# Attention, spatial gating, mLSTM and squared-ReLU MLP layers over 512 tokens

A Trainium2 kernel in Tile, and a series of changes to it. Each change is traced through the code, then its result is given.

The kernel runs two mixing layers, each followed by an MLP, on 512 tokens held as four blocks of 128. `w_fetch` loads each weight block by DMA and splits it into a high part `hi` and a low part `lo`, and `mm3` adds three of the four products of two such split operands in one PSUM bank. The eight PSUM banks are shared by tags `A` (2 slots), `B` (3), `C` (2) and `O` (1). ScalarE and VectorE evacuate the banks, while GpSimd takes powers, most memsets and some SBUF-only elementwise work. Tile derives all semaphores and slot releases from the reads and writes of each tile, so data dependences and slot counts order the engines.

## The inputs

The reference program's inputs, by name, type and shape:

~~~text
x: float32 [1, 512, 1024]
mix_norm_g: float32 [2, 1024]
mlp_norm_g: float32 [2, 1024]
mlp_w1: float32 [2, 1024, 4096]
mlp_w2: float32 [2, 4096, 1024]
ev_w_in: float32 [1, 1024, 2560]
ev_w_out: float32 [1, 1024, 1024]
sg_ln_g: float32 [1, 512]
sg_ln_b: float32 [1, 512]
sg_w: float32 [1, 8, 128, 128]
sg_b: float32 [1, 8, 128]
sb_q_norm_g: float32 [1, 64]
sb_k_norm_g: float32 [1, 64]
od_w_in: float32 [1, 1024, 3080]
od_conv_w: float32 [1, 4, 1024]
od_conv_b: float32 [1, 1024]
od_i_b: float32 [1, 4]
od_f_b: float32 [1, 4]
od_out_norm_g: float32 [1, 1024]
od_w_out: float32 [1, 1024, 1024]
~~~

## The kernel

This version passes the check below.

~~~python
import itertools
from contextlib import ExitStack
import numpy as np
import concourse.bacc as bacc
import concourse.bass as bass
import concourse.tile as tile
from concourse import mybir
from concourse.bass_utils import run_bass_kernel_spmd
from concourse.masks import make_identity
F32 = mybir.dt.float32
F32R = mybir.dt.float32r
BF16 = mybir.dt.bfloat16
AF = mybir.ActivationFunctionType
ALU = mybir.AluOpType
AX = mybir.AxisListType
P = 128
T = 512
NT = 4
D = 1024
KT = 8
EPS = 1e-6
NEG = -1e30
PC = {}
_o = 0
for _n, _w in (("mixg0", 8), ("qng", 1), ("kng", 1),
               ("ong", 8), ("convw", 32), ("convb", 8), ("sgb", 8)):
    PC[_n] = (_o, _o + _w)
    _o += _w
PCOLS = _o
def _col(v):
    return np.ascontiguousarray(v.reshape(-1, P).T)
def prepare(i):
    f = lambda n: np.asarray(i[n])
    x = f("x")[0]
    hu = []
    def act_cols(w, c0, width):
        per = 1024 // width
        t = w[:, c0:c0 + width].reshape(KT // per, per, P, width)
        for a in range(KT // per):
            hu.append(t[a].transpose(1, 0, 2).reshape(P, 1024))
    def stat_cols(w, c0):
        hu.append(w[:, c0:c0 + P].reshape(KT, P, P).transpose(1, 0, 2).reshape(P, 1024))
    def rows(w):
        for a in range(w.shape[0] // P):
            hu.append(w[a * P:(a + 1) * P])
    def mlp(l):
        w1, w2 = f("mlp_w1")[l], f("mlp_w2")[l]
        for g in range(8):
            for ft in range(4):
                stat_cols(w1, (4 * g + ft) * P)
            rows(w2[g * 512:(g + 1) * 512])
    ew, ow = f("ev_w_in")[0], f("od_w_in")[0]
    for c0 in (512, 0, 1536, 1024, 2048):
        act_cols(ew, c0, 512)
    rows(f("ev_w_out")[0])
    mlp(0)
    for h in range(4):
        if h != 1:
            act_cols(ow, 1024 + 256 * max(h, 1), 256)
        act_cols(ow, 2048 + 256 * h, 256)
        stat_cols(ow, 128 * h)
        stat_cols(ow, 512 + 128 * h)
    rows(f("od_w_out")[0])
    mlp(1)
    par = np.zeros((P, PCOLS), np.float32)
    def put(n, a):
        par[:a.shape[0], PC[n][0]:PC[n][1]] = a
    put("mixg0", _col(f("mix_norm_g")[0]))
    put("qng", np.tile(f("sb_q_norm_g")[0], 2)[:, None])
    put("kng", np.tile(f("sb_k_norm_g")[0], 2)[:, None])
    put("ong", _col(f("od_out_norm_g")[0]))
    put("convw", f("od_conv_w")[0].reshape(4, 8, P).transpose(2, 1, 0).reshape(P, 32))
    put("convb", _col(f("od_conv_b")[0]))
    put("sgb", f("sg_b")[0].T)
    v0 = np.concatenate([ow[:, 1024:1280], ow[:, 3072:3080]], 1)
    v0 = v0.reshape(2, 4, P, 264).transpose(0, 2, 1, 3).reshape(2, P, 1056)
    gains = [f("mlp_norm_g")[0], f("mix_norm_g")[1], f("mlp_norm_g")[1]]
    grow = np.stack([np.broadcast_to(g, (P, D)) for g in gains])
    gbias = np.broadcast_to(np.concatenate([f("od_i_b")[0], f("od_f_b")[0]]), (P, 8))
    sgw = f("sg_w")[0].transpose(2, 0, 1).reshape(P, 8 * P)
    lngb = np.stack([np.broadcast_to(f("sg_ln_g")[0], (P, 512)), np.broadcast_to(f("sg_ln_b")[0], (P, 512))], 1)
    s = np.arange(P)
    cm = np.zeros((P, 3 * P), np.float32)
    cm[:, 0:P] = np.where(s[None, :] < s[:, None], 0.0, NEG)
    cm[:, P:2 * P] = np.where(s[None, :] >= s[:, None], 0.0, NEG)
    cm[:, 2 * P:3 * P] = (s[None, :] >= s[:, None])
    return {
        "x": np.ascontiguousarray(x.reshape(NT, P, D)),
        "xT": np.ascontiguousarray(x.T.reshape(KT, P, NT, P).transpose(2, 1, 0, 3)),
        "wall": np.stack(hu),
        "par": par, "wv0": np.ascontiguousarray(v0), "grow": np.ascontiguousarray(grow), "gbias": np.ascontiguousarray(gbias), "sgw": np.ascontiguousarray(sgw), "lngb": np.ascontiguousarray(lngb), "cm": cm,
    }
def program(tc, I, O, dbg=None):
    nc = tc.nc
    with ExitStack() as ctx:
        _program(ctx, tc, nc, I, O, dbg or {})
def _program(ctx, tc, nc, I, O, dbg):
    pool = lambda n, b=1: ctx.enter_context(tc.tile_pool(name=n, bufs=b))
    act, dve, pe, gp = nc.scalar, nc.vector, nc.tensor, nc.gpsimd
    f = lambda t: t.bitcast(F32)
    const = pool("const")
    wpool = pool("w")
    xpool = pool("x")
    st = pool("st", 2)
    ps = ctx.enter_context(tc.tile_pool(name="ps", bufs=1, space=bass.MemoryType.PSUM))
    NB = {"A": 2, "B": 3, "C": 2, "O": 1}
    cnt = [0]
    def bank(tag, dt=F32):
        cnt[0] += 1
        return ps.tile([P, 512], dt, name=f"ps{tag}{cnt[0]}", tag=f"ps{tag}", bufs=NB[tag])
    def sm(w, name, bufs=4):
        cnt[0] += 1
        return st.tile([P, w], F32, name=f"{name}{cnt[0]}", tag=name, bufs=bufs)
    wall = I["wall"]
    n_hu = wall.shape[0] + 2
    V0 = 20 + 8 + 64
    wq = []
    LA = 6
    def w_fetch():
        i = len(wq)
        if i < 4:
            raw = ld.tile([P, 1024], F32, name=f"wr{i}", tag="wr0", bufs=4)
        else:
            raw = wpool.tile([P, 1056], F32, name=f"wr{i}", tag="wr", bufs=2)
        hi = wpool.tile([P, 1056], F32R, name=f"wh{i}", tag="wh", bufs=6)
        lo = wpool.tile([P, 1056], F32R, name=f"wl{i}", tag="wl", bufs=6)
        n = 1056 if 0 <= i - V0 < 2 else 1024
        src = I["wv0"][i - V0] if n == 1056 else wall[i if i < V0 else i - 2]
        nc.sync.dma_start(out=raw[:, :n], in_=src)
        act.activation(hi[:, :n], raw[:, :n], AF.Copy)
        dve.tensor_tensor(lo[:, :n], raw[:, :n], f(hi[:, :n]), op=ALU.subtract)
        wq.append((hi, lo))
    wpos = [0]
    def w_take(n):
        a = wpos[0]
        wpos[0] += n
        while len(wq) < min(n_hu, wpos[0] + LA):
            w_fetch()
        return wq[a:a + n]
    par = const.tile([P, PCOLS], F32, name="par")
    nc.sync.dma_start(out=par, in_=I["par"])
    pc = lambda n, k=0, w=1: par[:, PC[n][0] + k:PC[n][0] + k + w]
    xhi = xpool.tile([P, KT, T], F32R, name="xhi")
    xlo = xpool.tile([P, KT, T], F32R, name="xlo")
    xs = [xpool.tile([P, D], F32, name=f"xres{t}") for t in range(NT)]
    r1 = [None] * NT
    r2 = [None] * NT
    er2 = [None] * NT
    def tts(t):
        return slice(t * P, (t + 1) * P)
    def stats(t, want):
        a = sm(2, "ssq")
        for hf in range(2):
            j = junk.tile([P, 512], F32, name=f"jk{cnt[0]}_{hf}", tag="jk", bufs=1)
            act.activation(j, xs[t][:, hf * 512:(hf + 1) * 512], AF.Square, accum_out=a[:, hf:hf + 1])
        ms = sm(1, "ms")
        dve.tensor_tensor(ms, a[:, 0:1], a[:, 1:2], op=ALU.add)
        me = sm(1, "me")
        dve.tensor_scalar(me, ms, 1.0 / D, EPS, op0=ALU.mult, op1=ALU.add)
        if want == "r2":
            r = sm(1, "r2")
            dve.reciprocal(r, me)
            r2[t] = r
        else:
            r = sm(1, "r1")
            gp.tensor_tensor(r, me, nhalf[:, 0:1], op=ALU.pow)
            r1[t] = r
            if want == "r1e":
                e = sm(1, "er2")
                dve.tensor_scalar(e, me, EPS, None, op0=ALU.mult)
                er2[t] = e
    def split_scaled(dhi, dlo, src, g):
        act.activation(dhi, src, AF.Copy, scale=g)
        dve.scalar_tensor_tensor(dlo, src, g, f(dhi), op0=ALU.mult, op1=ALU.subtract)
    def split(dhi, dlo, src):
        act.activation(dhi, src, AF.Copy)
        dve.tensor_tensor(dlo, src, f(dhi), op=ALU.subtract)
    def x_transpose(t, tr, gb):
        for q in range(2):
            c = slice(q * 512, (q + 1) * 512)
            xg = tr.tile([P, 512], F32, name=f"xg{cnt[0]}", tag="xg", bufs=2)
            gp.tensor_tensor(xg, xs[t][:, c], gb[:, c], op=ALU.mult)
            b = bank("B")
            for k in range(4):
                pe.transpose(b[:, k * P:(k + 1) * P], xg[:, k * P:(k + 1) * P], ident)
            split(xhi[:, 4 * q:4 * q + 4, tts(t)], xlo[:, 4 * q:4 * q + 4, tts(t)], b.rearrange("p (k t) -> p k t", k=4))
    def mm3(out, lh, ll, rh, rl, first, last):
        pe.matmul(out, lhsT=lh, rhs=rh, start=first, stop=False)
        pe.matmul(out, lhsT=lh, rhs=rl, start=False, stop=False)
        pe.matmul(out, lhsT=ll, rhs=rh, start=False, stop=last)
    junk = pool("junk")
    nhalf = const.tile([P, 8], F32, name="nhalf")
    dve.memset(nhalf, -0.5)
    warm = sm(8, "warm")
    act.activation(warm, nhalf, AF.Gelu_apprx_tanh)
    g3 = pc("mixg0", 0, KT).unsqueeze(2).to_broadcast([P, KT, P])
    with tc.tile_pool(name="ld", bufs=1) as ld:
        xr = [ld.tile([P, KT, P], F32, name=f"xTr{t}") for t in range(NT)]
        def x_load(t, k0, k1, eng):
            v = xr[t][:, k0:k1]
            nc.sync.dma_start(out=v, in_=I["xT"][t][:, k0:k1])
            eng.tensor_tensor(v, v, g3[:, k0:k1], op=ALU.mult)
            split(xhi[:, k0:k1, tts(t)], xlo[:, k0:k1, tts(t)], v)
        x_load(0, 0, 2, dve)
        w_fetch()
        x_load(0, 2, KT, dve)
        w_fetch()
        w_fetch()
        w_fetch()
        for t in range(1, NT):
            x_load(t, 0, KT, gp)
        for t in range(NT):
            nc.sync.dma_start(out=xs[t], in_=I["x"][t])
            stats(t, "r1e")
    ident = const.tile([P, P], F32, name="ident")
    make_identity(nc, ident)
    identb = const.tile([P, P], BF16, name="identb")
    dve.tensor_copy(identb, ident)
    maskb = const.tile([P, P], BF16, name="maskb")
    tags = itertools.cycle("AAO")
    def act_chunk(hus, per, width, evac, tags=tags):
        for t in range(NT):
            b = bank(next(tags))
            for kt in range(KT):
                hi, lo = hus[kt // per]
                o = (kt % per) * width
                mm3(b[:, :width], xhi[:, kt, tts(t)], xlo[:, kt, tts(t)], hi[:, o:o + width], lo[:, o:o + width],
                    kt == 0, kt == KT - 1)
            evac(t, b[:, :width])
    def w_out(nk, hus, yh, yl):
        for t in range(NT):
            for hf in range(2):
                b = bank("A")
                for k in range(nk):
                    hi, lo = hus[k]
                    mm3(b, yh(k, t), yl(k, t), hi[:, hf * 512:(hf + 1) * 512], lo[:, hf * 512:(hf + 1) * 512],
                        k == 0, k == nk - 1)
                xv = xs[t][:, hf * 512:(hf + 1) * 512]
                dve.tensor_tensor(xv, b, xv, op=ALU.add)
            yield t
    def enter(gen, norm, want):
        with tc.tile_pool(name=f"tr{norm}", bufs=1) as tr:
            gb = tr.tile([P, D], F32, name=f"gb{norm}")
            nc.sync.dma_start(out=gb, in_=I["grow"][norm])
            def after(t):
                x_transpose(t, tr, gb)
                if want == "r1":
                    stats(t, want)
            for t in gen:
                if t:
                    after(t - 1)
            after(NT - 1)
        if want == "r2":
            for t in range(NT):
                stats(t, want)
    ev = ExitStack()
    epool = lambda n, b=1: ev.enter_context(tc.tile_pool(name=n, bufs=b))
    yap = epool("ya")
    yah = yap.tile([P, 4, T], F32R, name="yah")
    yal = yap.tile([P, 4, T], F32R, name="yal")
    with ExitStack() as gx:
        gpool = gx.enter_context(tc.tile_pool(name="gm", bufs=1))
        cm = gpool.tile([P, 3 * P], F32, name="cm")
        nc.sync.dma_start(out=cm, in_=I["cm"])
        dve.tensor_copy(maskb, cm[:, :P])
        lngb = gpool.tile([P, 2, 512], F32, name="lngb")
        nc.sync.dma_start(out=lngb, in_=I["lngb"])
        sgr = gpool.tile([P, 8 * P], F32, name="sgr")
        nc.sync.dma_start(out=sgr, in_=I["sgw"])
        sgh = gpool.tile([P, 8, P], F32R, name="sgh")
        sgl = gpool.tile([P, 8, P], F32R, name="sgl")
        s3 = sgr.rearrange("p (g t) -> p g t", g=8)
        dve.tensor_tensor(s3, s3, cm[:, 2 * P:].unsqueeze(1).to_broadcast([P, 8, P]), op=ALU.mult)
        split(sgh.rearrange("p g t -> p (g t)"), sgl.rearrange("p g t -> p (g t)"), sgr)
        vgh = gpool.tile([P, NT, 512], F32R, name="vgh")
        vgl = gpool.tile([P, NT, 512], F32R, name="vgl")
        mixed = gpool.tile([P, NT, 512], F32, name="mixed")
        def vg_evac(t, b):
            g = gpool.tile([P, 512], F32, name=f"vge{t}", tag="ge", bufs=3)
            act.activation(g, b, AF.Gelu_apprx_tanh, scale=r1[t])
            bs = sm(6, "bs")
            dve.bn_stats(bs, g)
            mv = sm(2, "mv")
            dve.bn_aggr(mv, bs)
            ve = sm(1, "ve")
            dve.tensor_scalar(ve, mv[:, 1:2], EPS, None, op0=ALU.add)
            rs = sm(1, "rs")
            gp.tensor_tensor(rs, ve, nhalf[:, 0:1], op=ALU.pow)
            dve.tensor_scalar(g, g, mv[:, 0:1], rs, op0=ALU.subtract, op1=ALU.mult)
            dve.tensor_tensor(g, g, lngb[:, 0, :], op=ALU.mult)
            dve.tensor_tensor(g, g, lngb[:, 1, :], op=ALU.add)
            split(vgh[:, t, :], vgl[:, t, :], g)
        act_chunk(w_take(4), 2, 512, vg_evac)
        def mixing():
            for gq in range(4):
                b = bank("B")
                for gi in range(2):
                    g = 2 * gq + gi
                    cs = slice(g * 64, (g + 1) * 64)
                    mm3(b[:, gi * 256:(gi + 1) * 256], sgh[:, g, :], sgl[:, g, :], vgh[:, :, cs], vgl[:, :, cs], True, True)
                for gi in range(2):
                    g = 2 * gq + gi
                    act.activation(mixed[:, :, g * 64:(g + 1) * 64],
                                   b[:, gi * 256:(gi + 1) * 256].rearrange("p (b c) -> p b c", b=NT),
                                   AF.Identity, bias=pc("sgb", g))
        def u_evac(t, b):
            g = gpool.tile([P, 512], F32, name=f"ue{t}", tag="ge", bufs=3)
            act.activation(g, b, AF.Gelu_apprx_tanh, scale=r1[t])
            if t == 0:
                mixing()
            dve.tensor_tensor(g, g, mixed[:, t, :], op=ALU.mult)
            c = bank("C")
            for k in range(4):
                pe.transpose(c[:, k * P:(k + 1) * P], g[:, k * P:(k + 1) * P], ident)
            split(yah[:, :, tts(t)], yal[:, :, tts(t)], c.rearrange("p (k t) -> p k t", k=4))
        act_chunk(w_take(4), 2, 512, u_evac)
    with ExitStack() as ax:
        ap = ax.enter_context(tc.tile_pool(name="at", bufs=1))
        qn = [ap.tile([P, 512], F32, name=f"qn{t}") for t in range(NT)]
        kn = [ap.tile([P, 1024], F32, name=f"kn{t}") for t in range(NT)]
        vc = ap.tile([P, NT, 8, 2, 64], F32R, name="vc")
        kng8 = ap.tile([P, 1], F32, name="kng8")
        dve.tensor_scalar(kng8, pc("kng"), 0.125, None, op0=ALU.mult)
        AO = (0, 512, 896, 1152)
        fl = lambda a: a[:, 0:3, :].rearrange("p k t -> p (k t)")
        ath = [fl(xhi), ap.tile([P, 1408], F32R, name="ath1")]
        atl = [fl(xlo), ap.tile([P, 1408], F32R, name="atl1")]
        def qk_evac(dst, dup):
            def ev_(t, b):
                j = junk.tile([P, 512], F32, name=f"sq{cnt[0]}", tag="jk", bufs=1)
                act.activation(j, b, AF.Square)
                ss = sm(8, "ss8")
                dve.tensor_reduce(ss, j.rearrange("p (h d) -> p h d", h=8), axis=AX.X, op=ALU.add)
                dve.tensor_scalar(ss, ss, 1.0 / 64, er2[t], op0=ALU.mult, op1=ALU.add)
                rs = sm(8, "rs8")
                gp.tensor_tensor(rs, ss, nhalf, op=ALU.pow)
                b3 = b.rearrange("p (h d) -> p h d", h=8)
                r3 = rs.unsqueeze(2).to_broadcast([P, 8, 64])
                if dup:
                    d4 = dst[t].rearrange("p (h e d) -> p h e d", h=8, e=2)
                    for e in range(2):
                        dve.tensor_tensor(d4[:, :, e, :], b3, r3, op=ALU.mult)
                else:
                    dve.tensor_tensor(dst[t].rearrange("p (h d) -> p h d", h=8), b3, r3, op=ALU.mult)
            return ev_
        act_chunk(w_take(4), 2, 512, qk_evac(kn, True))
        act_chunk(w_take(4), 2, 512, qk_evac(qn, False))
        def v_evac(t, b):
            split_scaled(vc[:, t, :, 0, :], vc[:, t, :, 1, :], b.rearrange("p (h d) -> p h d", h=8), r1[t])
        def tok_transpose(src, c0):
            c = bank("B")
            for t in range(NT):
                pe.transpose(c[:, tts(t)], src[t][:, c0:c0 + P], ident)
            return c
        qst = {}
        def head_scores(h):
            if h % 2 == 0:
                c = tok_transpose(qn, h * 64)
                for e in range(2):
                    es = slice(64 * e, 64 * e + 64)
                    qs = ap.tile([P, 512], F32R, name=f"qs{h + e}", tag="qs", bufs=3)
                    act.activation(qs[:64], c[es], AF.Copy, scale=pc("qng")[es])
                    dve.scalar_tensor_tensor(qs[64:], c[es], pc("qng")[es], f(qs[:64]), op0=ALU.mult, op1=ALU.subtract)
                    qst[h + e] = qs
            qs = qst[h]
            c = tok_transpose(kn, h * P)
            kh = ap.tile([P, 512], F32R, name=f"kh{h}", tag="kh", bufs=2)
            kl = ap.tile([P, 512], F32R, name=f"kl{h}", tag="kl", bufs=2)
            split_scaled(kh, kl, c, kng8)
            aa = [None] * NT
            z01 = None
            for tb in (3, 2, 1, 0):
                if tb > 1:
                    z = bank("B")
                else:
                    z01 = z01 if z01 is not None else bank("B")
                    z = z01[:, tb * 256:(tb + 1) * 256]
                n = P * (tb + 1)
                w = max(n, 256)
                pe.matmul(z[:, :w], lhsT=qs[:, tts(tb)], rhs=kh[:, :w], start=True, stop=False)
                pe.matmul(z[:, n - P:n], lhsT=identb, rhs=maskb[:, :P], start=False, stop=False)
                pe.matmul(z[:, :w], lhsT=qs[:, tts(tb)], rhs=kl[:, :w], start=False, stop=True)
                m = ap.tile([P, n], F32, name=f"m{h}_{tb}", tag=f"m{tb}", bufs=1)
                a = ap.tile([P, n], F32, name=f"a{h}_{tb}", tag=f"a{tb}", bufs=2)
                act.activation(m, z[:, :n], AF.Sigmoid, scale=-1.0)
                act.activation(a, z[:, :n], AF.Sigmoid)
                dve.tensor_tensor_scan(m[:, ::-1], m[:, ::-1], ones.to_broadcast([P, n]), 1.0,
                                       op0=ALU.mult, op1=ALU.mult)
                eng = dve if tb == 3 else gp
                eng.tensor_tensor(a[:, :n - 1], a[:, :n - 1], m[:, 1:n], op=ALU.mult)
                aa[tb] = a
            return aa
        ones = ap.tile([P, 1], F32, name="ones")
        gp.memset(ones, 1.0)
        def head_out(h, aa):
            hi, lo = ath[h % 2], atl[h % 2]
            for js in ((0,), (1,), (2, 3)):
                c = bank("C")
                n = 0
                for j in js:
                    for tb in range(j, NT):
                        pe.transpose(c[:, n:n + P], aa[tb][:, j * P:(j + 1) * P], ident)
                        n += P
                if len(js) == 1:
                    split(hi[:, AO[j]:AO[j] + n], lo[:, AO[j]:AO[j] + n], c[:, :n])
                else:
                    split(hi[:, 896:1152], lo[:, 896:1152], c[:, :256])
                    split(hi[:, 1280:1408], lo[:, 1280:1408], c[:, 256:384])
            o = bank("O")
            for j in range(NT):
                t0 = min(j, 2) * P
                v2 = vc[:, j, h].rearrange("p e d -> p (e d)")
                for i, w in enumerate((hi, lo)):
                    pe.matmul(o[:, t0:], lhsT=v2, rhs=w[:, AO[j]:AO[j] + T - t0], start=j == 0 and i == 0,
                              stop=j == NT - 1 and i == 1)
            pr = slice((h % 2) * 64, (h % 2) * 64 + 64)
            yh, yl = xhi[pr, 4 + h // 2, :], xlo[pr, 4 + h // 2, :]
            ot = junk.tile([P, T], F32, name=f"ot{h}", tag="jk", bufs=1)[pr]
            act.activation(ot, o[64:], AF.Copy)
            dve.tensor_tensor(ot, o[:64], ot, op=ALU.add)
            act.activation(yh, ot, AF.Copy)
            gp.tensor_tensor(yl, ot, f(yh), op=ALU.subtract)
        pend = [head_scores(0), head_scores(1)]
        act_chunk(w_take(4), 2, 512, v_evac, itertools.cycle("A"))
        for a in ath + atl:
            gp.memset(f(a[:, 1152:1280]), 0.0)
        for h in range(8):
            if 2 <= h + 1 < 8:
                pend.append(head_scores(h + 1))
            head_out(h, pend.pop(0))
        for _ in w_out(4, w_take(4), lambda k, t: yah[:, k, tts(t)], lambda k, t: yal[:, k, tts(t)]):
            pass
    ev.close()
    enter(w_out(4, w_take(4), lambda k, t: xhi[:, 4 + k, tts(t)], lambda k, t: xlo[:, 4 + k, tts(t)]), 0, "r2")
    def mlp(last, nxt):
        with tc.tile_pool(name="mlp", bufs=1) as mp:
            for g in range(8):
                hs = []
                for ft in range(4):
                    (wh, wl), = w_take(1)
                    b = bank("AC"[ft % 2])
                    parts = ((0, 512),) if g or ft > 1 else ((0, 256), (256, 512))
                    for a0, a1 in parts:
                        for kt in range(KT):
                            cs = slice(kt * P, (kt + 1) * P)
                            mm3(b[:, a0:a1], wh[:, cs], wl[:, cs], xhi[:, kt, a0:a1], xlo[:, kt, a0:a1], kt == 0, kt == KT - 1)
                    r = mp.tile([P, T], F32, name=f"r{cnt[0]}", tag="r", bufs=2)
                    act.activation(r, b, AF.Relu)
                    s = mp.tile([P, T], F32, name=f"s{cnt[0]}", tag="s", bufs=2)
                    dve.scalar_tensor_tensor(s, b, 0.0, r, op0=ALU.max, op1=ALU.mult)
                    hh = mp.tile([P, T], F32R, name=f"hh{cnt[0]}", tag="hh", bufs=8)
                    hl = mp.tile([P, T], F32R, name=f"hl{cnt[0]}", tag="hl", bufs=8)
                    split(hh, hl, s)
                    hs.append((hh, hl))
                ws = w_take(4)
                def group(g=g, hs=hs, ws=ws):
                  for t in range(NT):
                    for hf in range(2):
                        b = bank("B")
                        c2 = slice(hf * 512, (hf + 1) * 512)
                        for ft in range(4):
                            mm3(b, hs[ft][0][:, tts(t)], hs[ft][1][:, tts(t)], ws[ft][0][:, c2], ws[ft][1][:, c2],
                                ft == 0, ft == 3)
                        xv = xs[t][:, c2]
                        nq = 2 if last and g == 7 and t == NT - 1 else 1
                        for e in range(nq):
                            cq = slice(e * 512 // nq, (e + 1) * 512 // nq)
                            dve.scalar_tensor_tensor(xv[:, cq], b[:, cq], r2[t], xv[:, cq], op0=ALU.mult, op1=ALU.add)
                            if last and g == 7:
                                nc.sync.dma_start(out=O["out"][t][:, hf * 512 + cq.start:hf * 512 + cq.stop], in_=xv[:, cq])
                    yield t
                if g == 7 and nxt:
                    enter(group(), *nxt)
                else:
                    for _ in group():
                        pass
    if dbg.get("stop") == "even":
        for t in range(NT):
            nc.sync.dma_start(out=O["out"][t], in_=xs[t])
        return
    vx = ExitStack()
    vpool = vx.enter_context(tc.tile_pool(name="vp", bufs=1))
    gpre = vpool.tile([P, NT, 8], F32, name="gpre")
    gbias = vpool.tile([P, 8], F32, name="gbias")
    nc.sync.dma_start(out=gbias, in_=I["gbias"])
    vch = {}
    def v_tiles(h):
        vhs = [vpool.tile([P, 258], F32R, name=f"vh{h}_{t}", tag=f"vh{t}", bufs=2) for t in range(NT)]
        vls = [vpool.tile([P, 258], F32R, name=f"vl{h}_{t}", tag=f"vl{t}", bufs=2) for t in range(NT)]
        for t in range(NT):
            gp.memset(f(vhs[t][:, 256:257]), 1.0)
            gp.memset(f(vhs[t][:, 257:258]), 0.0)
            gp.memset(f(vls[t][:, 256:258]), 0.0)
        vch[h] = (vhs, vls)
    v_tiles(0)
    mlp(False, (1, "r1"))
    if dbg.get("stop") == "mlp0":
        for t in range(NT):
            nc.sync.dma_start(out=O["out"][t], in_=xs[t])
        return
    with ExitStack() as ox:
        op_ = ox.enter_context(tc.tile_pool(name="od", bufs=1))
        dslot = lambda n, dt: op_.tile([P, 1280], dt, name=n, tag="dd", bufs=7)
        dd = [dslot(f"dd{h}", F32) for h in range(4)]
        yo = {}
        DO = (0, 512, 896, 1152)
        gcol = [op_.tile([P, 68], F32, name=f"gcol{t}") for t in range(NT)]
        emax = [op_.tile([P, 4], F32, name=f"emax{t}") for t in range(NT)]
        R1b = op_.tile([P, T], F32, name="R1b")
        onesq = op_.tile([P, 1], F32, name="onesq")
        gp.memset(onesq, 1.0)
        o3 = ox.enter_context(ExitStack())
        late = []
        def lp():
            if not late:
                late.append(o3.enter_context(tc.tile_pool(name="od3", bufs=1)))
            return late[0]
        def chunk256(hus, evac, width=256):
            act_chunk(hus, 4, width, evac)
        sog = {}
        def proj_v(h):
            if h:
                v_tiles(h)
            vhs, vls = vch[h]
            def evac(t, b):
                if h == 0:
                    dve.scalar_tensor_tensor(gpre[:, t, :], b[:, 256:], r1[t], gbias, op0=ALU.mult, op1=ALU.add)
                split_scaled(vhs[t][:, :256], vls[t][:, :256], b[:, :256], r1[t])
            chunk256(w_take(2), evac, 256 if h else 264)
        def proj_og(h):
            so = [op_.tile([P, 256], F32, name=f"so{h}_{t}", tag=f"so{t}", bufs=2) for t in range(NT)]
            sog[h] = so
            chunk256(w_take(2), lambda t, b: act.activation(so[t], b, AF.Sigmoid, scale=r1[t]))
        def gates():
            with tc.tile_pool(name="gate", bufs=1) as g_:
                maskt = g_.tile([P, P], F32, name="maskt")
                nc.sync.dma_start(out=maskt, in_=I["cm"][:, P:2 * P])
                rb = bank("B")
                for t in range(NT):
                    pe.transpose(rb[:, tts(t)], r1[t].to_broadcast([P, P]), ident)
                act.activation(R1b, rb, AF.Copy)
                pi, pf = bank("B"), bank("B")
                for t in range(NT):
                    pe.transpose(pi[:4, tts(t)], gpre[:, t, 0:4], ident)
                    pe.transpose(pf[:4, tts(t)], gpre[:, t, 4:8], ident)
                row = lambda n: g_.tile([4, T], F32, name=n)
                lf, t1, B, G = row("lf"), row("t1"), row("Bc"), g_.tile([68, T], F32, name="G")
                gp.memset(G, 0.0)
                act.activation(t1, pf[:4], AF.Abs)
                act.activation(t1, t1, AF.Exp, scale=-1.0)
                act.activation(t1, t1, AF.Ln, bias=1.0)
                dve.scalar_tensor_tensor(lf, pf[:4], 0.0, t1, op0=ALU.min, op1=ALU.subtract)
                dve.tensor_tensor_scan(B, onesr, lf, 0.0, op0=ALU.mult, op1=ALU.add)
                dve.tensor_tensor(G[0:4], pi[:4], B, op=ALU.subtract)
                dve.tensor_tensor_scan(t1, onesr, G[0:4], 0.0, op0=ALU.mult, op1=ALU.max)
                dve.scalar_tensor_tensor(G[32:36], B, -1.0, t1, op0=ALU.mult, op1=ALU.subtract)
                dve.tensor_scalar(G[64:68], t1, -1.0, None, op0=ALU.mult)
                for t in range(NT):
                    c = bank("C")
                    pe.transpose(c[:, :68], G[:, tts(t)], ident[:68, :68])
                    dve.tensor_copy(gcol[t], c[:, :68])
                    act.activation(emax[t], c[:, 32:36], AF.Exp)
                for h in range(4):
                    nb = bank("B")
                    for t in range(NT):
                        pe.transpose(nb[:, tts(t)], gcol[t][:, 64 + h:65 + h].to_broadcast([P, P]), ident)
                    for j in range(3):
                        act.activation(dd[h][:, DO[j] + P:DO[j] + T - j * P], nb[:, (j + 1) * P:], AF.Exp, bias=gcol[j][:, h:h + 1])
                    nd = g_.tile([P, NT, P], F32, name=f"nd{h}", tag="nd", bufs=2)
                    dve.tensor_tensor(nd, nb.rearrange("p (j t) -> p j t", j=NT),
                                      maskt.unsqueeze(1).to_broadcast([P, NT, P]), op=ALU.add)
                    for j in range(NT):
                        act.activation(dd[h][:, DO[j]:DO[j] + P], nd[:, j, :], AF.Exp, bias=gcol[j][:, h:h + 1])
        onesr = onesq[0:4, 0:1].to_broadcast([4, T])
        def proj_qk(h, which):
            (wh, wl), = w_take(1)
            ct = which * 4 + h
            b = bank(next(tags))
            for kt in range(KT):
                cs = slice(kt * P, (kt + 1) * P)
                mm3(b, wh[:, cs], wl[:, cs], xhi[:, kt, :], xlo[:, kt, :], kt == 0, kt == KT - 1)
            qc = lp().tile([P, T + 4], F32, name=f"qc{ct}", tag="qc", bufs=2)
            gp.memset(qc[:, 0:4], 0.0)
            dve.tensor_tensor(qc[:, 4:], b, R1b, op=ALU.mult)
            y = lp().tile([P, T], F32, name=f"cy{ct}", tag="cy", bufs=3)
            cw = lambda i: par[:, PC["convw"][0] + ct * 4 + i:PC["convw"][0] + ct * 4 + i + 1]
            dve.tensor_scalar(y, qc[:, 4:], cw(3), pc("convb", ct), op0=ALU.mult, op1=ALU.add)
            for i in range(3):
                dve.scalar_tensor_tensor(y, qc[:, 1 + i:1 + i + T], cw(i), y, op0=ALU.mult, op1=ALU.add)
            sg = qc[:, 4:]
            act.activation(sg, y, AF.Sigmoid)
            if which:
                dve.scalar_tensor_tensor(y, y, float(128 ** -0.5), sg, op0=ALU.mult, op1=ALU.mult)
            else:
                dve.tensor_tensor(y, y, sg, op=ALU.mult)
            hi = lp().tile([P, T], F32R, name=f"qkh{ct}", tag=f"qkh{which}", bufs=1)
            lo = lp().tile([P, T], F32R, name=f"qkl{ct}", tag=f"qkl{which}", bufs=1)
            split(hi, lo, y)
            return hi, lo
        SO = (0, 512, 896, 1152)
        def mlstm(h, q, k):
            sh = lp().tile([P, 1408], F32R, name=f"sh{h}", tag="sh", bufs=1)
            sl = lp().tile([P, 1408], F32R, name=f"sl{h}", tag="sl", bufs=1)
            for j in range(NT):
                t0 = min(j, 2) * P
                n = T - j * P
                z = bank("B")
                mm3(z[:, t0:], k[0][:, tts(j)], k[1][:, tts(j)], q[0][:, t0:], q[1][:, t0:], True, True)
                s = lp().tile([P, T], F32, name=f"sx{h}_{j}", tag="cy", bufs=3)
                dve.tensor_tensor(s[:, :n], z[:, j * P:], dd[h][:, DO[j]:DO[j] + n], op=ALU.mult)
                split(sh[:, SO[j]:SO[j] + n], sl[:, SO[j]:SO[j] + n], s[:, :n])
            vhs, vls = vch[h]
            if h < 3:
                yo[h] = [dslot(f"yo{h}{n}", F32R)[:, :2 * T].rearrange("p (e t) -> p e t", e=2) for n in "hl"]
            else:
                yo[h] = [xhi[:, 6:8], xlo[:, 6:8]]
            for t in range(NT):
                nm = bank("B")
                for j in range(t + 1):
                    cs = slice(SO[j] + (t - j) * P, SO[j] + (t - j + 1) * P)
                    mm3(nm[:, :258], sh[:, cs], sl[:, cs], vhs[j], vls[j], j == 0, j == t)
                jk = junk.tile([P, 512], F32, name=f"jq{h}_{t}", tag="jk", bufs=1)
                sq = sm(1, "nsq")
                act.activation(jk[:, :256], nm[:, :256], AF.Square, accum_out=sq)
                dn = sm(1, "dn")
                act.activation(dn, nm[:, 256:257], AF.Abs)
                dve.tensor_scalar(dn, dn, emax[t][:, h:h + 1], None, op0=ALU.max)
                d2 = sm(1, "d2")
                dve.scalar_tensor_tensor(d2, dn, EPS, dn, op0=ALU.mult, op1=ALU.mult)
                dve.scalar_tensor_tensor(d2, sq, 1.0 / 256, d2, op0=ALU.mult, op1=ALU.add)
                rs = sm(1, "nrs")
                gp.tensor_tensor(rs, d2, nhalf[:, 0:1], op=ALU.pow)
                y = lp().tile([P, 256], F32, name=f"yn{h}_{t}", tag="yn", bufs=2)
                dve.scalar_tensor_tensor(y, nm[:, :256], rs, sog[h][t], op0=ALU.mult, op1=ALU.mult)
                c = bank("C")
                for e in range(2):
                    pe.transpose(c[:, e * P:(e + 1) * P], y[:, e * P:(e + 1) * P], ident)
                for e in range(2):
                    kt = 2 * h + e
                    split_scaled(yo[h][0][:, e, tts(t)], yo[h][1][:, e, tts(t)], c[:, e * P:(e + 1) * P], pc("ong", kt))
        for h in range(4):
            if h == 0:
                proj_v(0)
                gates()
                proj_v(1)
            elif h > 1:
                proj_v(h)
            proj_og(h)
            q = proj_qk(h, 0)
            k = proj_qk(h, 1)
            mlstm(h, q, k)
        yv = lambda n, k0: lambda k, t: yo[(k0 + k) // 2][n][:, (k0 + k) % 2, tts(t)]
        for _ in w_out(4, w_take(4), yv(0, 0), yv(1, 0)):
            pass
        o3.close()
        enter(w_out(4, w_take(4), yv(0, 4), yv(1, 4)), 2, "r2")
    vx.close()
    if dbg.get("stop") == "odd":
        for t in range(NT):
            nc.sync.dma_start(out=O["out"][t], in_=xs[t])
        return
    mlp(True, None)
def kernel(**inputs):
    arrays = prepare(inputs)
    nc = bacc.Bacc("TRN2", target_bir_lowering=False, num_devices=1)
    ins = {n: nc.dram_tensor(n, a.shape, mybir.dt.from_np(a.dtype), kind="ExternalInput").ap() for n, a in arrays.items()}
    out = nc.dram_tensor("out", (NT, P, D), F32, kind="ExternalOutput").ap()
    with tile.TileContext(nc, schedule_with_timeline_sim=True) as tc:
        program(tc, ins, {"out": out})
    r = run_bass_kernel_spmd(nc, [arrays], core_ids=[0])
    return r.results[0]["out"].reshape(1, T, D)
~~~

## The check

Each version is built for the chip and then run in the instruction-level simulator with its race detector on. The run must end, and the outputs must be finite and agree with the reference within bounds. A version can fail by a data race (a PSUM bank conflict among them), a semaphore race, a deadlock, NaN or inf, wrong values, a read of memory that it has not written, or a refusal by the build. The simulator fills memory that was never written with NaN and refuses most reads of bytes that still belong to an earlier tile. Tile gives a tile its slot at its first write; tiles of one tag take their slots in the order in which the code first writes them, while other ready work may be reordered; a deadlock over slots is found when the kernel is built.

## Change 1, to the kernel above

~~~diff
--- before.py
+++ after.py
@@ -116,6 +116,8 @@
     V0 = 20 + 8 + 64
     wq = []
     LA = 6
+    LAV = 4
+    RATE = 0.2
     def w_fetch():
         i = len(wq)
         if i < 4:
@@ -128,13 +130,13 @@
         src = I["wv0"][i - V0] if n == 1056 else wall[i if i < V0 else i - 2]
         nc.sync.dma_start(out=raw[:, :n], in_=src)
         act.activation(hi[:, :n], raw[:, :n], AF.Copy)
-        dve.tensor_tensor(lo[:, :n], raw[:, :n], f(hi[:, :n]), op=ALU.subtract)
+        (gp if i in range(14, 30) else dve).tensor_tensor(lo[:, :n], raw[:, :n], f(hi[:, :n]), op=ALU.subtract)
         wq.append((hi, lo))
     wpos = [0]
-    def w_take(n):
+    def w_take(n, la=LA):
         a = wpos[0]
         wpos[0] += n
-        while len(wq) < min(n_hu, wpos[0] + LA):
+        while len(wq) < min(n_hu, wpos[0] + la):
             w_fetch()
         return wq[a:a + n]
     par = const.tile([P, PCOLS], F32, name="par")
@@ -350,9 +352,18 @@
         def tok_transpose(src, c0):
             c = bank("B")
             for t in range(NT):
-                pe.transpose(c[:, tts(t)], src[t][:, c0:c0 + P], ident)
+                i = pe.transpose(c[:, tts(t)], src[t][:, c0:c0 + P], ident)
+            step(i)
             return c
         qst = {}
+        fill = []
+        acc = [0.0]
+        def step(ins):
+            acc[0] += RATE if fill else 0
+            if acc[0] >= 1:
+                acc[0] -= 1
+                with tc.issue_after(ins.ins):
+                    next(fill[0], None)
         def head_scores(h):
             if h % 2 == 0:
                 c = tok_transpose(qn, h * 64)
@@ -379,7 +390,7 @@
                 w = max(n, 256)
                 pe.matmul(z[:, :w], lhsT=qs[:, tts(tb)], rhs=kh[:, :w], start=True, stop=False)
                 pe.matmul(z[:, n - P:n], lhsT=identb, rhs=maskb[:, :P], start=False, stop=False)
-                pe.matmul(z[:, :w], lhsT=qs[:, tts(tb)], rhs=kl[:, :w], start=False, stop=True)
+                step(pe.matmul(z[:, :w], lhsT=qs[:, tts(tb)], rhs=kl[:, :w], start=False, stop=True))
                 m = ap.tile([P, n], F32, name=f"m{h}_{tb}", tag=f"m{tb}", bufs=1)
                 a = ap.tile([P, n], F32, name=f"a{h}_{tb}", tag=f"a{tb}", bufs=2)
                 act.activation(m, z[:, :n], AF.Sigmoid, scale=-1.0)
@@ -399,8 +410,9 @@
                 n = 0
                 for j in js:
                     for tb in range(j, NT):
-                        pe.transpose(c[:, n:n + P], aa[tb][:, j * P:(j + 1) * P], ident)
+                        i = pe.transpose(c[:, n:n + P], aa[tb][:, j * P:(j + 1) * P], ident)
                         n += P
+                step(i)
                 if len(js) == 1:
                     split(hi[:, AO[j]:AO[j] + n], lo[:, AO[j]:AO[j] + n], c[:, :n])
                 else:
@@ -411,8 +423,9 @@
                 t0 = min(j, 2) * P
                 v2 = vc[:, j, h].rearrange("p e d -> p (e d)")
                 for i, w in enumerate((hi, lo)):
-                    pe.matmul(o[:, t0:], lhsT=v2, rhs=w[:, AO[j]:AO[j] + T - t0], start=j == 0 and i == 0,
-                              stop=j == NT - 1 and i == 1)
+                    x_ = pe.matmul(o[:, t0:], lhsT=v2, rhs=w[:, AO[j]:AO[j] + T - t0], start=j == 0 and i == 0,
+                                   stop=j == NT - 1 and i == 1)
+                step(x_)
             pr = slice((h % 2) * 64, (h % 2) * 64 + 64)
             yh, yl = xhi[pr, 4 + h // 2, :], xlo[pr, 4 + h // 2, :]
             ot = junk.tile([P, T], F32, name=f"ot{h}", tag="jk", bufs=1)[pr]
@@ -420,15 +433,28 @@
             dve.tensor_tensor(ot, o[:64], ot, op=ALU.add)
             act.activation(yh, ot, AF.Copy)
             gp.tensor_tensor(yl, ot, f(yh), op=ALU.subtract)
+        def w_out_pieces(hus):
+            for t in range(NT):
+                for hf in range(2):
+                    c2 = slice(hf * 512, (hf + 1) * 512)
+                    for k in range(4):
+                        if k == 0:
+                            b = bank("A")
+                        mm3(b, yah[:, k, tts(t)], yal[:, k, tts(t)], hus[k][0][:, c2], hus[k][1][:, c2], k == 0, k == 3)
+                        if k == 3:
+                            xv = xs[t][:, c2]
+                            dve.tensor_tensor(xv, b, xv, op=ALU.add)
+                        yield
         pend = [head_scores(0), head_scores(1)]
-        act_chunk(w_take(4), 2, 512, v_evac, itertools.cycle("A"))
-        for a in ath + atl:
-            gp.memset(f(a[:, 1152:1280]), 0.0)
+        act_chunk(w_take(4, LAV), 2, 512, v_evac, itertools.cycle("A"))
+        pieces = w_out_pieces(w_take(4, 0))
+        fill[:] = [pieces]
         for h in range(8):
             if 2 <= h + 1 < 8:
                 pend.append(head_scores(h + 1))
             head_out(h, pend.pop(0))
-        for _ in w_out(4, w_take(4), lambda k, t: yah[:, k, tts(t)], lambda k, t: yal[:, k, tts(t)]):
+        fill.clear()
+        for _ in pieces:
             pass
     ev.close()
     enter(w_out(4, w_take(4), lambda k, t: xhi[:, 4 + k, tts(t)], lambda k, t: xlo[:, 4 + k, tts(t)]), 0, "r2")
~~~

The change issues the first output projection in pieces from `w_out_pieces` between attention steps, moves some weight subtractions to GpSimd, and removes the memset over `ath` and `atl`. Two things are to be checked: whether the `wh` and `wl` tiles that the pieces read keep their slots until the last piece, and whether columns 1152:1280 of `ath` and `atl` hold zeros whenever the `j == 3` matmuls read them.

`w_take(4, LAV)` raises `wpos` to 20 and fetches until `wq` holds 24 entries; `w_take(4, 0)` then returns entries 20 to 23 and fetches nothing. Tags `wh` and `wl` have six slots each, enough for entries 18 to 23. Entry 24 is fetched by the next `w_take(4)`, after `for _ in pieces`. A tile is released only after all its readers, so the pieces keep their weights.

In `head_out`, the group `(2, 3)` writes columns 896:1152 and 1280:1408. For `j == 3`, `AO[j]` is 1152 and `t0` is 256, so both matmuls read `w[:, 1152:1408]`. No line of `head_out` writes 1152:1280.

Head 0 reads `ath[0]`, a view of `xhi`: those columns hold `kt` 2, tokens 128:256. The bytes are its own, so its sums silently go wrong. Head 1 reads `ath[1]`, the tile `ath1`, never written there, on bytes used earlier by the closed `gm` pool. That read is refused. A chip would add the stale bytes to tokens 256:384.

Verdict: it reads memory that it has not written, or goes out of bounds.

Result: the version read memory that it had not written, or went out of bounds.

~~~text
RuntimeError: Attempt to read data for sbuf tensor ath1_635 (id: 136) accessed memory that's potentially conflicting with
  - ue1_540 (line 309, 
~~~

## Change 2, to the kernel above

~~~diff
--- before.py
+++ after.py
@@ -318,7 +318,8 @@
         ap = ax.enter_context(tc.tile_pool(name="at", bufs=1))
         qn = [ap.tile([P, 512], F32, name=f"qn{t}") for t in range(NT)]
         kn = [ap.tile([P, 1024], F32, name=f"kn{t}") for t in range(NT)]
-        vc = ap.tile([P, NT, 8, 2, 64], F32R, name="vc")
+        vh = ap.tile([P, NT, 512], F32R, name="vh")
+        vl = ap.tile([P, NT, 512], F32R, name="vl")
         kng8 = ap.tile([P, 1], F32, name="kng8")
         dve.tensor_scalar(kng8, pc("kng"), 0.125, None, op0=ALU.mult)
         AO = (0, 512, 896, 1152)
@@ -346,7 +347,7 @@
         act_chunk(w_take(4), 2, 512, qk_evac(kn, True))
         act_chunk(w_take(4), 2, 512, qk_evac(qn, False))
         def v_evac(t, b):
-            split_scaled(vc[:, t, :, 0, :], vc[:, t, :, 1, :], b.rearrange("p (h d) -> p h d", h=8), r1[t])
+            split_scaled(vh[:, t, :], vl[:, t, :], b, r1[t])
         def tok_transpose(src, c0):
             c = bank("B")
             for t in range(NT):
@@ -407,27 +408,22 @@
                     split(hi[:, 896:1152], lo[:, 896:1152], c[:, :256])
                     split(hi[:, 1280:1408], lo[:, 1280:1408], c[:, 256:384])
             o = bank("O")
+            hs = slice(h * 64, (h + 1) * 64)
             for j in range(NT):
                 t0 = min(j, 2) * P
-                v2 = vc[:, j, h].rearrange("p e d -> p (e d)")
-                for i, w in enumerate((hi, lo)):
-                    pe.matmul(o[:, t0:], lhsT=v2, rhs=w[:, AO[j]:AO[j] + T - t0], start=j == 0 and i == 0,
-                              stop=j == NT - 1 and i == 1)
+                mm3(o[:64, t0:], vh[:, j, hs], vl[:, j, hs], hi[:, AO[j]:AO[j] + T - t0], lo[:, AO[j]:AO[j] + T - t0],
+                    j == 0, j == NT - 1)
             pr = slice((h % 2) * 64, (h % 2) * 64 + 64)
             yh, yl = xhi[pr, 4 + h // 2, :], xlo[pr, 4 + h // 2, :]
-            ot = junk.tile([P, T], F32, name=f"ot{h}", tag="jk", bufs=1)[pr]
-            act.activation(ot, o[64:], AF.Copy)
-            dve.tensor_tensor(ot, o[:64], ot, op=ALU.add)
-            act.activation(yh, ot, AF.Copy)
-            gp.tensor_tensor(yl, ot, f(yh), op=ALU.subtract)
-        pend = [head_scores(0), head_scores(1)]
+            act.activation(yh, o[:64], AF.Copy)
+            dve.tensor_tensor(yl, o[:64], f(yh), op=ALU.subtract)
+        pend = head_scores(0)
         act_chunk(w_take(4), 2, 512, v_evac, itertools.cycle("A"))
         for a in ath + atl:
             gp.memset(f(a[:, 1152:1280]), 0.0)
         for h in range(8):
-            if 2 <= h + 1 < 8:
-                pend.append(head_scores(h + 1))
-            head_out(h, pend.pop(0))
+            cur, pend = pend, head_scores(h + 1) if h < 7 else None
+            head_out(h, cur)
         for _ in w_out(4, w_take(4), lambda k, t: yah[:, k, tts(t)], lambda k, t: yal[:, k, tts(t)]):
             pass
     ev.close()
@@ -462,12 +458,9 @@
                             mm3(b, hs[ft][0][:, tts(t)], hs[ft][1][:, tts(t)], ws[ft][0][:, c2], ws[ft][1][:, c2],
                                 ft == 0, ft == 3)
                         xv = xs[t][:, c2]
-                        nq = 2 if last and g == 7 and t == NT - 1 else 1
-                        for e in range(nq):
-                            cq = slice(e * 512 // nq, (e + 1) * 512 // nq)
-                            dve.scalar_tensor_tensor(xv[:, cq], b[:, cq], r2[t], xv[:, cq], op0=ALU.mult, op1=ALU.add)
-                            if last and g == 7:
-                                nc.sync.dma_start(out=O["out"][t][:, hf * 512 + cq.start:hf * 512 + cq.stop], in_=xv[:, cq])
+                        dve.scalar_tensor_tensor(xv, b, r2[t], xv, op0=ALU.mult, op1=ALU.add)
+                        if last and g == 7:
+                            nc.sync.dma_start(out=O["out"][t][:, c2], in_=xv)
                     yield t
                 if g == 7 and nxt:
                     enter(group(), *nxt)
~~~

The change replaces `vc` with separate `vh` and `vl`, forms each head's output with `mm3` in `o[:64]`, computes scores one head ahead, and stores each final block whole. Two things are to be checked: whether `mm3` accumulates every product of one head in `o[:64]`, and whether the split from `o[:64]` into `yh` and `yl` lands on partitions `pr` for odd and even heads.

`v_evac` fills 512 columns of `vh` and `vl` per token block, and `hs` selects the 64 columns of head `h`. For each of four `j`, `mm3` issues `vh` by `hi`, `vh` by `lo` and `vl` by `hi`. Only the first of these twelve matmuls starts a group. There `t0` is 0, so it covers all 512 columns of `o[:64]`, and the other eleven add onto set bits. Low times low is left out, as `mm3` does everywhere, which costs only rounding.

`o[:64]` lies on partitions 0 to 63; `yh` and `yl` start at partition 0 for even heads and 64 for odd ones. Each operand carries its own start partition, with 64 channels. The subtraction reads `f(yh)`, so it follows the activation. It has one PSUM and one SBUF input, which VectorE accepts.

`head_scores(h + 1)` precedes `head_out(h, cur)`, so two sets of `a` tiles live together, and each tag `a{tb}` has `bufs=2`. The final DMA reads `xv` after its add.

Verdict: it passes the check.

Result: the version passed the check.

## Change 3, on top of change 2

~~~diff
--- before.py
+++ after.py
@@ -128,13 +128,13 @@
         src = I["wv0"][i - V0] if n == 1056 else wall[i if i < V0 else i - 2]
         nc.sync.dma_start(out=raw[:, :n], in_=src)
         act.activation(hi[:, :n], raw[:, :n], AF.Copy)
-        dve.tensor_tensor(lo[:, :n], raw[:, :n], f(hi[:, :n]), op=ALU.subtract)
+        (gp if i in range(14, 30) else dve).tensor_tensor(lo[:, :n], raw[:, :n], f(hi[:, :n]), op=ALU.subtract)
         wq.append((hi, lo))
     wpos = [0]
-    def w_take(n):
+    def w_take(n, la=LA):
         a = wpos[0]
         wpos[0] += n
-        while len(wq) < min(n_hu, wpos[0] + LA):
+        while len(wq) < min(n_hu, wpos[0] + la):
             w_fetch()
         return wq[a:a + n]
     par = const.tile([P, PCOLS], F32, name="par")
@@ -195,20 +195,17 @@
     act.activation(warm, nhalf, AF.Gelu_apprx_tanh)
     g3 = pc("mixg0", 0, KT).unsqueeze(2).to_broadcast([P, KT, P])
     with tc.tile_pool(name="ld", bufs=1) as ld:
-        xr = [ld.tile([P, KT, P], F32, name=f"xTr{t}") for t in range(NT)]
-        def x_load(t, k0, k1, eng):
-            v = xr[t][:, k0:k1]
-            nc.sync.dma_start(out=v, in_=I["xT"][t][:, k0:k1])
-            eng.tensor_tensor(v, v, g3[:, k0:k1], op=ALU.mult)
-            split(xhi[:, k0:k1, tts(t)], xlo[:, k0:k1, tts(t)], v)
-        x_load(0, 0, 2, dve)
-        w_fetch()
-        x_load(0, 2, KT, dve)
-        w_fetch()
-        w_fetch()
-        w_fetch()
-        for t in range(1, NT):
-            x_load(t, 0, KT, gp)
+        xr = []
+        for t in range(NT):
+            xr.append(ld.tile([P, KT, P], F32, name=f"xTr{t}"))
+            nc.sync.dma_start(out=xr[t], in_=I["xT"][t])
+            if t == 0:
+                w_fetch()
+                w_fetch()
+                w_fetch()
+                w_fetch()
+            (dve if t == 0 else gp).tensor_tensor(xr[t], xr[t], g3, op=ALU.mult)
+            split(xhi[:, :, tts(t)], xlo[:, :, tts(t)], xr[t])
         for t in range(NT):
             nc.sync.dma_start(out=xs[t], in_=I["x"][t])
             stats(t, "r1e")
~~~

The change moves the low-part subtraction of weight fetches 14 to 29 to GpSimd, gives `w_take` a look-ahead argument, and loads each `xr` tile with one DMA. Two things are to be checked: whether each `wr` slot stays unwritten until the GpSimd subtraction has read it, and whether every `split` into `xhi` and `xlo` reads an `xr[t]` that is fully loaded and scaled by `g3`.

From fetch 4 on, `raw` has tag `wr` with two slots, so fetch `i + 2` reuses the slot of fetch `i`. The DMA is the first write of the new tile. The old tile is released after all its accessors, the last of which are the `AF.Copy` activation and the subtraction, on whichever engine that runs. The DMAs of fetches 16 to 31 therefore wait for GpSimd. That instruction touches only SBUF, and the matmuls that read `lo` depend on it. No caller passes `la`, so the look-ahead stays 6.

One DMA fills all of `xr[t]`, `tensor_tensor(xr[t], xr[t], g3, op=ALU.mult)` reads and rewrites all of it, and both instructions of `split` read the product. Each step depends on the one before through the same bytes, and `g3` is a view of `par`, so its DMA is awaited too. The four `w_fetch` calls between touch only `raw`, `hi` and `lo`. The slices `tts(t)` are disjoint and cover all 512 tokens.

Verdict: it passes the check.

Result: the version passed the check.

## Change 4, on top of change 3

~~~diff
--- before.py
+++ after.py
@@ -128,13 +128,13 @@
         src = I["wv0"][i - V0] if n == 1056 else wall[i if i < V0 else i - 2]
         nc.sync.dma_start(out=raw[:, :n], in_=src)
         act.activation(hi[:, :n], raw[:, :n], AF.Copy)
-        (gp if i in range(14, 30) else dve).tensor_tensor(lo[:, :n], raw[:, :n], f(hi[:, :n]), op=ALU.subtract)
+        dve.tensor_tensor(lo[:, :n], raw[:, :n], f(hi[:, :n]), op=ALU.subtract)
         wq.append((hi, lo))
     wpos = [0]
-    def w_take(n, la=LA):
+    def w_take(n):
         a = wpos[0]
         wpos[0] += n
-        while len(wq) < min(n_hu, wpos[0] + la):
+        while len(wq) < min(n_hu, wpos[0] + LA):
             w_fetch()
         return wq[a:a + n]
     par = const.tile([P, PCOLS], F32, name="par")
@@ -213,7 +213,7 @@
     make_identity(nc, ident)
     identb = const.tile([P, P], BF16, name="identb")
     dve.tensor_copy(identb, ident)
-    maskb = const.tile([P, P], BF16, name="maskb")
+    maskb = const.tile([P, 2 * P], BF16, name="maskb")
     tags = itertools.cycle("AAO")
     def act_chunk(hus, per, width, evac, tags=tags):
         for t in range(NT):
@@ -259,7 +259,7 @@
         gpool = gx.enter_context(tc.tile_pool(name="gm", bufs=1))
         cm = gpool.tile([P, 3 * P], F32, name="cm")
         nc.sync.dma_start(out=cm, in_=I["cm"])
-        dve.tensor_copy(maskb, cm[:, :P])
+        dve.tensor_copy(maskb, cm[:, :2 * P])
         lngb = gpool.tile([P, 2, 512], F32, name="lngb")
         nc.sync.dma_start(out=lngb, in_=I["lngb"])
         sgr = gpool.tile([P, 8 * P], F32, name="sgr")
@@ -523,8 +523,6 @@
             chunk256(w_take(2), lambda t, b: act.activation(so[t], b, AF.Sigmoid, scale=r1[t]))
         def gates():
             with tc.tile_pool(name="gate", bufs=1) as g_:
-                maskt = g_.tile([P, P], F32, name="maskt")
-                nc.sync.dma_start(out=maskt, in_=I["cm"][:, P:2 * P])
                 rb = bank("B")
                 for t in range(NT):
                     pe.transpose(rb[:, tts(t)], r1[t].to_broadcast([P, P]), ident)
@@ -556,11 +554,10 @@
                         pe.transpose(nb[:, tts(t)], gcol[t][:, 64 + h:65 + h].to_broadcast([P, P]), ident)
                     for j in range(3):
                         act.activation(dd[h][:, DO[j] + P:DO[j] + T - j * P], nb[:, (j + 1) * P:], AF.Exp, bias=gcol[j][:, h:h + 1])
-                    nd = g_.tile([P, NT, P], F32, name=f"nd{h}", tag="nd", bufs=2)
-                    dve.tensor_tensor(nd, nb.rearrange("p (j t) -> p j t", j=NT),
-                                      maskt.unsqueeze(1).to_broadcast([P, NT, P]), op=ALU.add)
                     for j in range(NT):
-                        act.activation(dd[h][:, DO[j]:DO[j] + P], nd[:, j, :], AF.Exp, bias=gcol[j][:, h:h + 1])
+                        pe.matmul(nb[:, tts(j)], lhsT=identb, rhs=maskb[:, P:], start=False, stop=j == NT - 1, skip_group_check=True)
+                    for j in range(NT):
+                        act.activation(dd[h][:, DO[j]:DO[j] + P], nb[:, tts(j)], AF.Exp, bias=gcol[j][:, h:h + 1])
         onesr = onesq[0:4, 0:1].to_broadcast([4, T])
         def proj_qk(h, which):
             (wh, wl), = w_take(1)
~~~

The change returns the weight subtractions to VectorE, widens `maskb`, and adds the gate mask to `nb` by matmuls in place of the `nd` addition. Two things are to be checked: whether the off-diagonal `Exp` activations read `nb` before any mask is added, and whether the written-bits of all four blocks of `nb` are set when the `start=False` matmuls reach them.

The three off-diagonal `Exp` activations read `nb[:, (j + 1) * P:]` and are traced before the mask matmuls that write those columns. Tile orders a write after earlier reads of the same bytes, so these activations see unmasked values. The first place holds.

`nb` is one 2 KiB bank filled by four `pe.transpose` calls of 128 columns each. Each call begins its own group. The Trainium skill's page "PSUM — Partial Sum Buffer" states that such a first write clears the written-bits of the whole bank, not only of its own columns. The fourth transpose therefore leaves bits set only in columns 384:512.

The mask matmuls use `start=False`. For `j` 0, 1 and 2 the bits are clear, so each overwrites its block with the mask; only block 3 adds. The diagonal `Exp` then loses the term `-t1` for these blocks. In token blocks 1 and 2, which span 128:384, diagonal weights no longer share the factor of the off-diagonal ones, so the mLSTM rows are wrong.

Verdict: it gives wrong values.

Result: the version gave wrong values.

~~~text
output 0 (1, 512, 1024): relative error 1.033e-01 (under 2e-2 is asked for); farthest at (0, 256, 761): 2.2237372398376465 for 7.833284854888916
~~~

## Change 5, on top of change 3

~~~diff
--- before.py
+++ after.py
@@ -128,13 +128,13 @@
         src = I["wv0"][i - V0] if n == 1056 else wall[i if i < V0 else i - 2]
         nc.sync.dma_start(out=raw[:, :n], in_=src)
         act.activation(hi[:, :n], raw[:, :n], AF.Copy)
-        (gp if i in range(14, 30) else dve).tensor_tensor(lo[:, :n], raw[:, :n], f(hi[:, :n]), op=ALU.subtract)
+        dve.tensor_tensor(lo[:, :n], raw[:, :n], f(hi[:, :n]), op=ALU.subtract)
         wq.append((hi, lo))
     wpos = [0]
-    def w_take(n, la=LA):
+    def w_take(n):
         a = wpos[0]
         wpos[0] += n
-        while len(wq) < min(n_hu, wpos[0] + la):
+        while len(wq) < min(n_hu, wpos[0] + LA):
             w_fetch()
         return wq[a:a + n]
     par = const.tile([P, PCOLS], F32, name="par")
@@ -415,7 +415,7 @@
             act.activation(yh, o[:64], AF.Copy)
             dve.tensor_tensor(yl, o[:64], f(yh), op=ALU.subtract)
         pend = head_scores(0)
-        act_chunk(w_take(4), 2, 512, v_evac, itertools.cycle("A"))
+        act_chunk(w_take(4), 2, 512, v_evac)
         for a in ath + atl:
             gp.memset(f(a[:, 1152:1280]), 0.0)
         for h in range(8):
@@ -431,7 +431,7 @@
                 hs = []
                 for ft in range(4):
                     (wh, wl), = w_take(1)
-                    b = bank("AC"[ft % 2])
+                    b = bank("A")
                     parts = ((0, 512),) if g or ft > 1 else ((0, 256), (256, 512))
                     for a0, a1 in parts:
                         for kt in range(KT):
~~~

The change returns the weight subtractions to VectorE, lets the value projection cycle through the default `tags`, and takes every first-layer bank of `mlp` from tag `A`. Two things are to be checked: whether the single `psO` slot passes from the value projection to `o` in `head_out` without a circular wait, and whether both `psA` slots are released by the reads of `b` before `mlp` reuses them.

`tags` cycles through `AAO`, and the four earlier projections draw 16 banks. The value projection draws `A`, `O`, `A`, `A`. Its `psO` bank at `t` 1 waits for the query projection's `psO` bank of `t` 2, which `qk_evac` releases. `v_evac` reads its own bank and `r1[t]`, needing nothing from `head_out`. The next `psO` tile is `o` of head 0, later in the code; its matmuls need `vh` and `vl` in any case. `head_scores(0)` uses only tag `B`. The waits run one way.

In `mlp`, `b` is read by the `AF.Relu` activation and by the `scalar_tensor_tensor` into `s`, and by nothing else. With two `psA` slots, the bank of `ft + 2` waits for these two reads of bank `ft`. They need an `r` and an `s` slot, two each, freed by the products and splits of earlier `ft`. A split needs one of eight `hh` and `hl` slots, freed by the second-layer matmuls of group `g - 2`, earlier in the code. None of these waits points forward.

Verdict: it passes the check.

Result: the version passed the check.

## Change 6, to the kernel above

~~~diff
--- before.py
+++ after.py
@@ -116,6 +116,8 @@
     V0 = 20 + 8 + 64
     wq = []
     LA = 6
+    LAV = 4
+    RATE = 0.2
     def w_fetch():
         i = len(wq)
         if i < 4:
@@ -128,13 +130,13 @@
         src = I["wv0"][i - V0] if n == 1056 else wall[i if i < V0 else i - 2]
         nc.sync.dma_start(out=raw[:, :n], in_=src)
         act.activation(hi[:, :n], raw[:, :n], AF.Copy)
-        dve.tensor_tensor(lo[:, :n], raw[:, :n], f(hi[:, :n]), op=ALU.subtract)
+        (gp if i in range(14, 30) else dve).tensor_tensor(lo[:, :n], raw[:, :n], f(hi[:, :n]), op=ALU.subtract)
         wq.append((hi, lo))
     wpos = [0]
-    def w_take(n):
+    def w_take(n, la=LA):
         a = wpos[0]
         wpos[0] += n
-        while len(wq) < min(n_hu, wpos[0] + LA):
+        while len(wq) < min(n_hu, wpos[0] + la):
             w_fetch()
         return wq[a:a + n]
     par = const.tile([P, PCOLS], F32, name="par")
@@ -350,9 +352,18 @@
         def tok_transpose(src, c0):
             c = bank("B")
             for t in range(NT):
-                pe.transpose(c[:, tts(t)], src[t][:, c0:c0 + P], ident)
+                i = pe.transpose(c[:, tts(t)], src[t][:, c0:c0 + P], ident)
+            step(i)
             return c
         qst = {}
+        fill = []
+        acc = [0.0]
+        def step(ins):
+            acc[0] += RATE if fill else 0
+            if acc[0] >= 1:
+                acc[0] -= 1
+                with tc.issue_after(ins.ins):
+                    next(fill[0], None)
         def head_scores(h):
             if h % 2 == 0:
                 c = tok_transpose(qn, h * 64)
@@ -379,7 +390,7 @@
                 w = max(n, 256)
                 pe.matmul(z[:, :w], lhsT=qs[:, tts(tb)], rhs=kh[:, :w], start=True, stop=False)
                 pe.matmul(z[:, n - P:n], lhsT=identb, rhs=maskb[:, :P], start=False, stop=False)
-                pe.matmul(z[:, :w], lhsT=qs[:, tts(tb)], rhs=kl[:, :w], start=False, stop=True)
+                step(pe.matmul(z[:, :w], lhsT=qs[:, tts(tb)], rhs=kl[:, :w], start=False, stop=True))
                 m = ap.tile([P, n], F32, name=f"m{h}_{tb}", tag=f"m{tb}", bufs=1)
                 a = ap.tile([P, n], F32, name=f"a{h}_{tb}", tag=f"a{tb}", bufs=2)
                 act.activation(m, z[:, :n], AF.Sigmoid, scale=-1.0)
@@ -399,8 +410,9 @@
                 n = 0
                 for j in js:
                     for tb in range(j, NT):
-                        pe.transpose(c[:, n:n + P], aa[tb][:, j * P:(j + 1) * P], ident)
+                        i = pe.transpose(c[:, n:n + P], aa[tb][:, j * P:(j + 1) * P], ident)
                         n += P
+                step(i)
                 if len(js) == 1:
                     split(hi[:, AO[j]:AO[j] + n], lo[:, AO[j]:AO[j] + n], c[:, :n])
                 else:
@@ -420,15 +432,30 @@
             dve.tensor_tensor(ot, o[:64], ot, op=ALU.add)
             act.activation(yh, ot, AF.Copy)
             gp.tensor_tensor(yl, ot, f(yh), op=ALU.subtract)
+        def w_out_pieces(hus):
+            for t in range(NT):
+                for hf in range(2):
+                    c2 = slice(hf * 512, (hf + 1) * 512)
+                    for k in range(4):
+                        if k == 0:
+                            b = bank("A")
+                        mm3(b, yah[:, k, tts(t)], yal[:, k, tts(t)], hus[k][0][:, c2], hus[k][1][:, c2], k == 0, k == 3)
+                        if k == 3:
+                            xv = xs[t][:, c2]
+                            dve.tensor_tensor(xv, b, xv, op=ALU.add)
+                        yield
         pend = [head_scores(0), head_scores(1)]
-        act_chunk(w_take(4), 2, 512, v_evac, itertools.cycle("A"))
+        act_chunk(w_take(4, LAV), 2, 512, v_evac, itertools.cycle("A"))
+        pieces = w_out_pieces(w_take(4, 0))
+        fill[:] = [pieces]
         for a in ath + atl:
             gp.memset(f(a[:, 1152:1280]), 0.0)
         for h in range(8):
             if 2 <= h + 1 < 8:
                 pend.append(head_scores(h + 1))
             head_out(h, pend.pop(0))
-        for _ in w_out(4, w_take(4), lambda k, t: yah[:, k, tts(t)], lambda k, t: yal[:, k, tts(t)]):
+        fill.clear()
+        for _ in pieces:
             pass
     ev.close()
     enter(w_out(4, w_take(4), lambda k, t: xhi[:, 4 + k, tts(t)], lambda k, t: xlo[:, 4 + k, tts(t)]), 0, "r2")
~~~

The change issues the first output projection in pieces from `w_out_pieces` after chosen attention instructions, shortens the weight look-ahead there, and moves some weight subtractions to GpSimd. Two things are to be checked: whether each `psA` bank keeps its partial sum across the attention instructions between its four pieces, and whether the `wh` and `wl` tiles in `hus` can be filled and held until the last piece without a circular wait.

Each `psA` bank takes twelve matmuls over four pieces, with `start` only in the first matmul of `k == 0`. The attention matmuls and transposes between pieces write tags `B`, `C` and `O`, and the slots 2 + 3 + 2 + 1 give every tile its own one of eight banks. The Trainium skill's page "PSUM — Partial Sum Buffer" states that a starting matmul clears bits only in its own bank. The partial sum and its bits therefore survive. The bank is released by `dve.tensor_tensor(xv, b, xv, op=ALU.add)` after `k == 3`.

The query projection's `w_take(4)` has already fetched entries up to 21. `w_take(4, LAV)` adds 22 and 23, which reuse the `wh` and `wl` slots of 16 and 17. Those are freed by the value projection, which precedes every piece and waits for none. `w_take(4, 0)` fetches nothing, so in the code entry 24 is fetched after the last piece. `issue_after` only places a piece behind an attention instruction, and attention needs no `psA`, `wh` or `wl` slot. No circle closes.

Verdict: it passes the check.

Result: the version passed the check.

## Change 7, on top of change 6

~~~diff
--- before.py
+++ after.py
@@ -410,9 +410,8 @@
                 n = 0
                 for j in js:
                     for tb in range(j, NT):
-                        i = pe.transpose(c[:, n:n + P], aa[tb][:, j * P:(j + 1) * P], ident)
+                        pe.transpose(c[:, n:n + P], aa[tb][:, j * P:(j + 1) * P], ident)
                         n += P
-                step(i)
                 if len(js) == 1:
                     split(hi[:, AO[j]:AO[j] + n], lo[:, AO[j]:AO[j] + n], c[:, :n])
                 else:
@@ -423,8 +422,9 @@
                 t0 = min(j, 2) * P
                 v2 = vc[:, j, h].rearrange("p e d -> p (e d)")
                 for i, w in enumerate((hi, lo)):
-                    pe.matmul(o[:, t0:], lhsT=v2, rhs=w[:, AO[j]:AO[j] + T - t0], start=j == 0 and i == 0,
-                              stop=j == NT - 1 and i == 1)
+                    x_ = pe.matmul(o[:, t0:], lhsT=v2, rhs=w[:, AO[j]:AO[j] + T - t0], start=j == 0 and i == 0,
+                                   stop=j == NT - 1 and i == 1)
+                step(x_)
             pr = slice((h % 2) * 64, (h % 2) * 64 + 64)
             yh, yl = xhi[pr, 4 + h // 2, :], xlo[pr, 4 + h // 2, :]
             ot = junk.tile([P, T], F32, name=f"ot{h}", tag="jk", bufs=1)[pr]
~~~

The change moves the `step` call in `head_out` from after each group of transposes to after each pair of matmuls into `o`. Two things are to be checked: whether the open accumulation in `o` keeps its sums and written-bits when pieces write their `psA` bank between values of `j`, and whether every piece of `w_out_pieces` is issued exactly once, in order, before `ev.close()`.

For `j == 0`, `t0` is 0 and the `hi` matmul starts the group over all 512 columns of `o`; the seven later matmuls use `start=False`. A piece called by `step(x_)` writes its own `psA` bank, starting it at `k == 0`. The Trainium skill's page "PSUM — Partial Sum Buffer" confines the clearing of written-bits to the bank being written. Tag `O` has a separate slot that no piece touches, so the bits and sums of `o` remain for the next `j`.

`fill` is set after `head_scores(0)` and `head_scores(1)`. The remaining six score calls make 6 steps for even heads and 5 for odd ones, 33 in all; eight `head_out` calls make 4 each, 32 in all. At `RATE` 0.2 these 65 steps release 13 of the generator's 32 pieces. After `fill.clear()`, `for _ in pieces` resumes the same generator and issues the other 19, before `ev.close()`. A generator resumes after its last `yield`, so no piece repeats or is skipped, and the four `k` of a bank stay in order.

Verdict: it passes the check.

Result: the version passed the check.
